# A change to a kernel

A Trainium2 kernel in raw Bass. Each change is traced through the code before it is run; then its result is given, and at the end why.

## The inputs

From the reference program:

~~~python
D_MODEL = 1024
BATCH = 1
SEQ = 512
DEPTH = 2
N_MIXERS = 2
ROPE_THETA = 500000.0
RMS_EPS = 1e-6
Q_BLOCK = 128
MLA_HEADS = 16
MLA_NOPE = 128
MLA_ROPE = 64
MLA_V = 128
MLA_QK = MLA_NOPE + MLA_ROPE
MLA_Q_LORA = 384
MLA_KV_LORA = 256
MLA_IN = MLA_Q_LORA + MLA_KV_LORA + MLA_ROPE + MLA_HEADS * MLA_V
NSA_HEADS = 16
NSA_GROUPS = 4
NSA_HPG = NSA_HEADS // NSA_GROUPS
NSA_DK = 96
NSA_DV = 64
NSA_ROT = NSA_DK // 4
CMP_LEN = 32
CMP_STRIDE = 16
SEL_LEN = 64
N_SELECT = 16
WINDOW = 512
NSA_Q_BLOCK = 64
SEL_FORCE = 1e4
NSA_SIZES = (NSA_HEADS * NSA_DK,
             NSA_GROUPS * NSA_DK, NSA_GROUPS * NSA_DV,
             NSA_GROUPS * NSA_DK, NSA_GROUPS * NSA_DV,
             NSA_GROUPS * NSA_DK, NSA_GROUPS * NSA_DV,
             3 * NSA_HEADS, NSA_HEADS * NSA_DV)
NSA_IN = sum(NSA_SIZES)
kernel_name = "hybrid_mla_nsa_gated_trunk"
_drawn_inputs = setup_inputs
def setup_inputs(seed: int = 0) -> dict:
    key = jax.random.key(seed)
    k = jax.random.split(key, 24)
    n_mla = (DEPTH + N_MIXERS - 1) // N_MIXERS
    n_nsa = (DEPTH + N_MIXERS - 2) // N_MIXERS
    def dense(kk, shape):
        return jax.random.normal(kk, shape, jnp.float32) * shape[-2] ** -0.5
    def gain(kk, shape):
        return 1.0 + 0.05 * jax.random.normal(kk, shape, jnp.float32)
    x = jax.random.normal(k[0], (BATCH, SEQ, D_MODEL), jnp.float32)
    offsets = jax.random.randint(k[1], (BATCH, 1), 0, 1024, dtype=jnp.int32)
    positions = offsets + jnp.arange(SEQ, dtype=jnp.int32)[None, :]
    return {
        "x": x,
        "positions": positions,
        "norm_g": gain(k[2], (DEPTH, D_MODEL)),
        "mla_w_in": dense(k[3], (n_mla, D_MODEL, MLA_IN)),
        "mla_g_cq": gain(k[4], (n_mla, MLA_Q_LORA)),
        "mla_w_uq": dense(k[5], (n_mla, MLA_Q_LORA, MLA_HEADS * MLA_QK)),
        "mla_g_ckv": gain(k[6], (n_mla, MLA_KV_LORA)),
        "mla_w_ukv": dense(k[7], (n_mla, MLA_KV_LORA, MLA_HEADS * (MLA_NOPE + MLA_V))),
        "mla_g_q": gain(k[8], (n_mla, MLA_QK)),
        "mla_g_k": gain(k[9], (n_mla, MLA_QK)),
        "mla_w_out": dense(k[10], (n_mla, MLA_HEADS * MLA_V, D_MODEL)),
        "nsa_w_in": dense(k[11], (n_nsa, D_MODEL, NSA_IN)),
        "nsa_g_q": gain(k[12], (n_nsa, NSA_DK)),
        "nsa_g_k": gain(k[13], (n_nsa, 3, NSA_DK)),
        "nsa_pe_k": 0.02 * jax.random.normal(k[14], (n_nsa, CMP_LEN, NSA_DK), jnp.float32),
        "nsa_w1_k": dense(k[15], (n_nsa, CMP_LEN * NSA_DK, NSA_DK)),
        "nsa_w2_k": dense(k[16], (n_nsa, NSA_DK, NSA_DK)),
        "nsa_pe_v": 0.02 * jax.random.normal(k[17], (n_nsa, CMP_LEN, NSA_DV), jnp.float32),
        "nsa_w1_v": dense(k[18], (n_nsa, CMP_LEN * NSA_DV, NSA_DV)),
        "nsa_w2_v": dense(k[19], (n_nsa, NSA_DV, NSA_DV)),
        "nsa_w_out": dense(k[20], (n_nsa, NSA_HEADS * NSA_DV, D_MODEL)),
    }
def setup_inputs(seed=0):
    import zlib
    import numpy as np
    out = dict(_drawn_inputs(seed))
    spreads = {}
    factors = {'norm_g': 3.798,
     'mla_g_cq': 8.0,
     'mla_g_ckv': 7.961,
     'mla_g_q': 8.0,
     'mla_g_k': 8.0,
     'nsa_g_q': 8.0,
     'nsa_g_k': 8.0,
     'nsa_pe_k': 8.0,
     'nsa_pe_v': 64.0}
    for name, (base, spread) in spreads.items():
        noise = np.random.default_rng([zlib.crc32(name.encode()), seed]).standard_normal(out[name].shape)
        drawn = base * np.exp(spread * noise) if base else spread * noise
        out[name] = __import__('jax').numpy.asarray(drawn.astype(out[name].dtype))
    for name, factor in factors.items():
        out[name] = (out[name] * factor).astype(out[name].dtype)
    return out
~~~

## The kernel

This version passes the check below. Parts that the changes do not touch are left out, as marked.

~~~python
from contextlib import ExitStack
import numpy as np
import concourse.bass as bass
from concourse import mybir
F32 = mybir.dt.float32
F32R = mybir.dt.float32r
BF16 = mybir.dt.bfloat16
I32 = mybir.dt.int32
ACT = mybir.ActivationFunctionType
ALU = mybir.AluOpType
AX = mybir.AxisListType
P = 128
# ... lines 13 to 46 left out
KP = 4
# ... lines 48 to 55 left out
        self.eng, self.sem, self.n, self.base = eng, sem, 0, 0
# ... lines 57 to 70 left out
def trunk(nc, x, positions, inv_freq, norm_g, mla_w_in, mla_g_cq, mla_w_uq, mla_g_ckv, mla_w_ukv,
          mla_g_q, mla_g_k, mla_w_out, nsa_w_in, nsa_g_q, nsa_g_k, nsa_pe_k, nsa_w1_k, nsa_w2_k,
          nsa_pe_v, nsa_w1_v, nsa_w2_v, nsa_w_out, out):
    with ExitStack() as whole:
        names = set()
        def sem(name):
            assert name not in names
            names.add(name)
            return whole.enter_context(nc.semaphore(name))
# ... lines 80 to 108 left out
        KB = 1024
# ... lines 110 to 120 left out
        with ExitStack() as layer:
            z_sb = at_slab("z_sb", 0, [P, NT, ZZ])
            with ExitStack() as ctx:
# ... lines 124 to 130 left out
                negmax = place("negmax", 21 * KB + 128, [P, 2, NT])
                rowsum = place("rowsum", 21 * KB + 160, [P, 2, NT])
                rinv = place("rinv", 21 * KB + 192, [P, NT])
                ms_q = place("ms_q", 21 * KB + 224, [P, NT, 2])
                ms_k = place("ms_k", 21 * KB + 256, [P, NT])
                h_hi = place("h_hi", 22 * KB, [P, DM // P, SEQ], F32R)
                h_lo = place("h_lo", 38 * KB, [P, DM // P, SEQ], F32R)
                qn = place("qn", 22 * KB, [P, QRING, 2, WIDE])
                kv_sb = place("kv_sb", 38 * KB, [P, 4 * NT, WKV])
                c_sb = place("c_sb", 54 * KB, [P, NT, CC])
                junk_x = place("junk_x", 65 * KB, [P, DM])
                junk_c = place("junk_c", 69 * KB, [P, CQ])
                rot_pe = place("rot_pe", 71 * KB, [P, 4, NT, HALF0])
                pos_i = place("pos_i", 75 * KB, [P, NT + 1], I32)
                pos_f = place("pos_f", 75 * KB + 32, [P, NT + 1])
                freq = place("freq", 75 * KB + 64, [P, FREQS])
                ang = place("ang", 76 * KB, [P, (NT + 1) * FREQS])
                turns = place("turns", 77 * KB, [P, (NT + 1) * FREQS])
                red = place("red", 78 * KB, [P, (NT + 1) * FREQS])
                quarter = place("quarter", 79 * KB, [P, (NT + 1) * FREQS])
                g_rows = place("g_rows", 80 * KB, [32, P])
                warm = place("warm", 81 * KB, [P, P])
                zeros = place("zeros", 82 * KB, [P, NT * NC])
                HALF, NZ = CW // 2, ZZ // CW
                h_sum = [(place(f"h_sum_hi{n}", (80 + 8 * n) * KB, [P, KP, HALF], F32R),
                          place(f"h_sum_lo{n}", (84 + 8 * n) * KB, [P, KP, HALF], F32R)) for n in range(3)]
                h_part = [place(f"h_part{n}", (84 + 8 * n) * KB, [P, KP, HALF]) for n in range(3)]
                h_sum4 = place("h_sum4", 65 * KB, [P, KP, HALF])
                w_diff = place("w_diff", 76 * KB, [P, KP, HALF])
                wh_first = place("wh_first", 54 * KB, [P, KQ * WQ + KKV * WKV])
                qkT_hi = [place(f"qkT_hi{a}", (54 + 8 * a) * KB, [P, 4, SEQ], F32R) for a in range(2)]
                qkT_lo = [place(f"qkT_lo{a}", (70 + 8 * a) * KB, [P, 3, SEQ], F32R) for a in range(2)]
                kn = place("kn", 86 * KB, [P, QRING, WIDE])
                rot = place("rotq", 92 * KB, [P, 4, 2, HALF0])
                sq_junk = place("sq_junk", 93 * KB, [P, 2 * QK + NOPE])
                below = [place(f"below{a}", (76 + 8 * a) * KB, [P, SEQ]) for a in range(2)]
                prob = place("prob", 95 * KB, [P, 2, SEQ])
                probT = place("probT", 99 * KB, [P, 2, SEQ])
                pos_loaded, gains_loaded, rows_loaded, clear = (sem(n) for n in (
                    "pos_loaded", "gains_loaded", "rows_loaded", "clear"))
                x_in = [sem(f"x_in{t}") for t in range(NT)]
                made, g_turned, g_copied, x_turned, h_hi_made, h_lo_made = (sem(n) for n in (
                    "made", "g_turned", "g_copied", "x_turned", "h_hi_made", "h_lo_made"))
                table_ready, angle_step, x_squared, r_made = (sem(n) for n in (
                    "table_ready", "angle_step", "x_squared", "r_made"))
                a_landed = [sem(f"a_landed{s}") for s in range(2)]
                a_hi, a_lo, a_lo0, a_used, a_done, c_left = (sem(n) for n in (
# ... lines 178 to 184 stand in the diff
                head_w = lambda b: b[:, :, :].rearrange("p k c -> p (k c)")[:, 0:KQ * WQ + KKV * WKV]
                wh_hi, wh_lo = [head_w(b) for b in w_hi], [head_w(b) for b in w_lo]
                wh_raw = lambda p: (wh_first, head_w(w_raw[0]), head_w(w_raw[1]))[min(p, 2)]
                score_bank, pt_bank, o_bank = [bank[0], bank[1]], bank[2], bank[3]
                x_bank = [bank[6], bank[7]]
                wq_landed, wq_hi_made, wq_ready = sem("wq_landed"), sem("wq_hi_made"), sem("wq_ready")
                wk_landed, wk_hi_made, wk_ready = sem("wk_landed"), sem("wk_hi_made"), sem("wk_ready")
                q_done, q_squares, q_factors, q_scaled, q_rotated = (sem(n) for n in (
                    "q_done", "q_squares", "q_factors", "q_scaled", "q_rotated"))
                kv_done, k_squares, kv_out, k_factors, k_scaled, k_rotated = (sem(n) for n in (
                    "kv_done", "k_squares", "kv_out", "k_factors", "k_scaled", "k_rotated"))
                x_free = sem("x_free")
                x_done, x_hi = sem("x_done"), sem("x_hi")
                s_done, max_done, exp_done = sem("s_done"), sem("max_done"), sem("exp_done")
                t_done, pt_ready, pv_done, o_free = sem("t_done"), sem("pt_ready"), sem("pv_done"), sem("o_free")
                dve_sem, pool_sem = sem("dve_o_mla"), sem("pool_o_mla")
                SLOTS0, KV0, T0 = H * NT, -8, -4
                q_at = {KV0 + m if m < NT else 2 * m - 10: m for m in range(H // 2 * NT)}
                q_tile = q_at.get
                q_of = lambda m: bank[(4, 0, 3, 2)[m]] if m < NT else bank[4]
                kv_of = lambda m: bank[1] if m < 2 * NT and m % 2 else bank[5]
                k_tile = lambda s: s - KV0 if 0 <= s - KV0 < SLOTS0 else None
                x_tile = lambda s: s - T0 if 0 <= s - T0 < SLOTS0 else None
                q_weights = lambda s: (s + 12) // 8 if (s + 12) % 8 == 0 and (s + 12) // 8 < H // 2 else None
                k_weights = lambda s: (s + 10) // 4 if (s + 10) % 4 == 0 and (s + 10) // 4 < H else None
                wq_of = lambda w, k: w[:, k * WQ:(k + 1) * WQ]
                wkv_of = lambda w, k: w[:, KQ * WQ + k * WKV:KQ * WQ + (k + 1) * WKV]
                chunks = [(0, CC // 2), (CC // 2, CC // 2)] + [(CC + c * CW, CW) for c in range(ZZ // CW)]
                NCC = 2
                NB = 7 * NZ
                LATENT_AT = (8, 11, 13, 15, 17)
                at_raw = lambda r, c: w_raw[r][:, :, c * HALF:(c + 1) * HALF]
                in_ring = lambda ring, i: ring[i % 4 // 2][:, :, i % 2 * HALF:(i % 2 + 1) * HALF]
                w_block = [at_raw(0, 0), at_raw(0, 0), w_diff[:, :, :], at_raw(0, 1), at_raw(1, 0), at_raw(1, 1),
                           w_diff[:, :, :]]
                is_diff = lambda b: b in (1, 2, 3, 6)
                diffs = lambda i: 4 * (i // 7) + (0, 1, 2, 3, 3, 3, 4)[i % 7]
                h_half = lambda k, t: (h_hi[:, k * KP:(k + 1) * KP, t * HALF:(t + 1) * HALF],
                                       h_lo[:, k * KP:(k + 1) * KP, t * HALF:(t + 1) * HALF])
                h_block = [h_half(0, 0), h_sum[0], h_sum[1], h_sum[2], h_half(1, 0), h_half(0, 1), h_half(1, 1)]
                z_bank = lambda i: bank[i % 4 if i < NB - 2 else (3, 2)[i - NB + 2]]
                bank_user = lambda i: i - 4 if i < NB - 2 else i - (3, 5)[i - NB + 2]
                Z_STEPS = 7
                two = lambda b: b[:, :].rearrange("p (t c) -> p t c", t=2)
                def z_at(q, t, c):
                    return z_sb[:, 2 * t:2 * t + 2, q * CW + c * HALF:q * CW + (c + 1) * HALF]
                w_rows = mla_w_in[0].rearrange("(k p) c -> p k c", p=P)
# ... lines 232 to 284 left out
                def sparse_attention():
# ... lines 286 to 577 left out
                    def gpsimd(pool):
                        o = Order(pool, pool_s)
                        def w_low(g):
                            pool.wait_ge(w_hi_made, g + 1)
                            nc.gpsimd.tensor_tensor(w_lo[g % 2][:, :, :], w_raw[g % 2][:, :, :],
                                                    w_hi[g % 2][:, :, :].bitcast(F32), ALU.subtract).then_inc(w_lo_made, 1)
# ... lines 584 to 595 left out
                    def vector(dve):
                        o = Order(dve, dve_s)
                        def low(n):
                            dve.wait_ge(q_hi, n + 1)
                            nc.vector.tensor_tensor(qT_lo[n % 2][:, :], x_bank[0:DK, :], qT_hi[n % 2][0:DK, :].bitcast(F32),
                                                    ALU.subtract).then_inc(q_lo, 1)
# ... lines 602 to 613 left out
                        def compressed_max(n):
# ... lines 615 to 621 left out
                            nc.vector.tensor_tensor(c_s[:, :, :], c_s[:, :, :],
                                                    c_max[:, :].unsqueeze(2).to_broadcast([P, NT, NC]),
                                                    ALU.subtract).then_inc(c_shift, 1)
# ... lines 625 to 655 left out
                        def o_low(k):
                            dve.wait_ge(o1_hi_made, k + 1)
                            nc.vector.tensor_tensor(o_lo[k][:, :], turn_bank[k % 2][:, :], o_hi[k][:, :].bitcast(F32),
                                                    ALU.subtract).then_inc(o1_lo_made, 1)
# ... lines 660 to 808 left out
                def _(pe):
# ... lines 810 to 826 left out
                                   start=kt == 0, stop=kt == 2 * KP - 1)
                    def turn_latent(k):
                        if k == 0:
                            pe.wait_ge(c_left, NCC * NT)
                        if k >= 4:
                            pe.wait_ge(c_lo_made, k - 3)
                        for t in range(NT):
                            last = nc.tensor.transpose(bank[4 + k % 4][:, t * P:(t + 1) * P],
                                                       c_sb[:, t, k * P:(k + 1) * P], ident[:, :])
                        last.then_inc(c_turned, 1)
                    pe.wait_ge(a_lo0, 1)
                    for k in range(KP):
                        pe.wait_ge(h_lo_made, k + 1)
                        for t in range(NT):
                            if k == 0 and t:
                                pe.wait_ge(h_lo_made, t + 1)
                            last = product(0, t, k)
                    last.then_inc(a_used, 1)
                    pe.wait_ge(a_lo, 1)
                    for t in range(NT):
                        for k in range(KP, 2 * KP):
                            if t == 0:
                                pe.wait_ge(h_lo_made, k + 1)
                            last = product(0, t, k)
                        last.then_inc(a_done, 1)
                    for j in range(2):
                        pe.wait_ge(a_lo, 2 + j)
                        for t in range(NT):
                            if j == 0:
                                pe.wait_ge(c_left, t + 1)
                            for k in range(KP):
                                last = product(1, t, j * KP + k)
                            if j:
                                last.then_inc(a_done, 1)
                        if j == 0:
                            last.then_inc(a_used, 1)
                    def bank_left(i):
                        q, b = i // 7, i % 7
                        if b == 0:
                            pe.wait_ge(z_copied, q + 1)
                        else:
                            pe.wait_ge(z_sum, Z_STEPS * q + (2, 1, 4, 5, 6, 7)[b - 1])
                    def z_product(q, b):
                        i = 7 * q + b
                        pe.wait_ge(z_lo, i + 1)
                        if q == 0 and b < 4:
# ... lines 873 to 882 stand in the diff
                            tok = slice(t * P, (t + 1) * P)
                            for k in range(KP):
                                last = mm3(nc, dst[:, t * HALF:(t + 1) * HALF], (a[0][:, k, tok], a[1][:, k, tok]),
                                           (hi[:, k, :], lo[:, k, :]), start=k == 0, stop=k == KP - 1)
                        last.then_inc(z_used, 1)
                    def project_q(m):
                        p, t = m // NT, m % NT
                        if t == 0:
                            pe.wait_ge(wq_ready, p + 1)
                        if m == 0:
                            pe.wait_ge(c_lo_made, KQ + KKV)
                        if 0 < m < NT:
                            pe.wait_ge(z_sum, Z_STEPS * NZ - (3, 1, 0)[m - 1])
                        if m == NT:
                            pe.wait_ge(q_scaled, 1)
                        if m > NT:
                            pe.wait_ge(q_scaled, m)
                        tok = slice(t * P, (t + 1) * P)
                        for k in range(KQ):
                            last = mm3(nc, q_of(m)[:, 0:WQ], (c_hi[:, k, tok], c_lo[:, k, tok]),
                                       (wq_of(wh_hi[p % 2], k), wq_of(wh_lo[p % 2], k)), start=k == 0, stop=k == KQ - 1)
                        last.then_inc(q_done, 1)
                    def project_kv(m):
                        n, t = m // NT, m % NT
                        if t == 0:
                            pe.wait_ge(wk_ready, n + 1)
                        if m == 0:
                            pe.wait_ge(c_lo_made, KQ + KKV)
                        if m == 1:
                            pe.wait_ge(z_sum, Z_STEPS * NZ - 2)
                        if 2 <= m <= 2 * NT:
                            pe.wait_ge(kv_out, m - 1)
                        if m > 2 * NT:
                            pe.wait_ge(kv_out, m)
                        tok = slice(t * P, (t + 1) * P)
                        for k in range(KKV):
                            last = mm3(nc, kv_of(m)[:, 0:WKV], (c_hi[:, KQ + k, tok], c_lo[:, KQ + k, tok]),
                                       (wkv_of(wh_hi[n % 2], k), wkv_of(wh_lo[n % 2], k)), start=k == 0, stop=k == KKV - 1)
                        last.then_inc(kv_done, 1)
                    def turn(m):
                        n, t = m // NT, m % NT
                        mq = n // 2 * NT + t
                        pe.wait_ge(q_rotated, mq + 1)
                        pe.wait_ge(k_rotated, m + 1)
                        pe.wait_ge(k_scaled, m + 1)
                        if m > 1:
# ... lines 929 to 1151 left out
                def _(act):
# ... lines 1153 to 1169 left out
                    def sum_hi(n):
                        act.wait_ge(s_made, n + 1)
                        if n < 3:
                            nc.scalar.activation(h_sum[n][0][:, :, :], h_part[n][:, :, :], ACT.Copy).then_inc(s_hi, 1)
                        else:
                            act.wait_ge(a_done, NT * NCC)
                            nc.scalar.activation(h_half(0, 1)[0], h_sum4[:, :, :], ACT.Copy).then_inc(s_hi, 1)
# ... lines 1177 to 1443 left out
                            block_hi(2)
                            sum_hi(3)
                        block_hi(p + 3)
                        if p == NB:
                            kv_stats(0)
                            q_stats(0)
                            split_kv(1)
                            split_q(1)
                        elif p:
                            z_leave(p - 1)
                        if 4 <= p < 4 + 3 * NT:
                            c_square(p - 4)
                        if p in LATENT_AT:
                            k = LATENT_AT.index(p)
                            act.wait_ge(c_turned, k + 1)
                            nc.scalar.activation(c_hi[:, k, :], bank[4 + k % 4][:, :], ACT.Copy,
                                                 scale=g_c[:, k:k + 1]).then_inc(c_hi_made, 1)
                    slots(step)
                    first_high, attend = sparse_scalar(act)
                    middle()
                    attend()
                @block.gpsimd
                def _(pool):
                    oa = Order(pool, pool_a)
                    nc.gpsimd.memset(pos_i[:, :], 0)
                    nc.gpsimd.memset(g_rows[:, :], 0.0).then_inc(clear, 1)
                    nc.gpsimd.memset(minus_half[:, :], -0.5)
                    oa.link(nc.gpsimd.memset(zeros[:, :], 0.0))
                    z = zeros[:, 0:P]
                    nc.gpsimd.affine_select(out=ident[:, :], in_=z, compare_op=ALU.not_equal, fill=1.0,
                                            base=0, pattern=[[-1, P]], channel_multiplier=1).then_inc(made, 1)
                    nc.gpsimd.affine_select(out=identb[:, :], in_=z, compare_op=ALU.not_equal, fill=1.0,
                                            base=0, pattern=[[-1, P]], channel_multiplier=1)
                    nc.gpsimd.memset(band[:, 0:SEQ - P], 0.0)
                    nc.gpsimd.affine_select(out=causal, in_=z, compare_op=ALU.is_ge, fill=NEG,
                                            base=0, pattern=[[-1, P]], channel_multiplier=1)
                    nc.gpsimd.affine_select(out=cmask[:, :, :], in_=z.rearrange("p (i n) -> p i n", n=NC),
                                            compare_op=ALU.is_ge, fill=NEG, base=-(LCMP - 1),
                                            pattern=[[P, NT], [-STRIDE, NC]], channel_multiplier=1
                                            ).then_inc(made, 1)
                    def lo(g):
                        pool.wait_ge(a_hi, g + 1)
                        width = chunks[g // 2][1]
                        nc.gpsimd.tensor_tensor(w_lo[g % 2][:, :, 0:width], w_raw[g % 2][:, :, 0:width],
                                                w_hi[g % 2][:, :, 0:width].bitcast(F32), ALU.subtract).then_inc(a_lo, 1)
                    lo(1)
# ... lines 1490 to 1495 stand in the diff
                    oa.link(nc.gpsimd.tensor_tensor(ms_c[:, :, 1:2], ms_c[:, :, 1:2], minus_half[:, 0:NT].unsqueeze(2),
                                                    ALU.pow))
                    nc.gpsimd.tensor_tensor(ms_c[:, :, 0:1], ms_c[:, :, 1:2], ms_c[:, :, 1:2], ALU.mult).then_inc(c_factor, 1)
                    pool.wait_ge(c_factor, 1)
                    pool.wait_ge(kpe_step, 4)
                    o = Order(pool, pool_sem)
                    pool.wait_ge(z_used, NB)
                    nc.gpsimd.memset(qkT_lo[0][ROPE:P, 2, :].bitcast(F32), 0.0)
                    o.link(nc.gpsimd.memset(qkT_lo[1][ROPE:P, 2, :].bitcast(F32), 0.0))
                    def q_factor(m):
                        pool.wait_ge(q_squares, m + 1)
                        at = ms_q[:, m % NT, :]
                        o.link(nc.gpsimd.tensor_tensor(at, at, kpe_ms[:, m % NT, 0:1].to_broadcast([P, 2]), ALU.add))
                        nc.gpsimd.tensor_tensor(at, at, minus_half[:, 0:2], ALU.pow).then_inc(q_factors, 1)
                    def k_factor(m):
                        t = m % NT
                        pool.wait_ge(k_squares, m + 1)
                        at = ms_k[:, t:t + 1]
                        o.link(nc.gpsimd.tensor_scalar(at, at, ms_c[:, t, 0:1], kpe_ms[:, t, 1:2], ALU.mult, ALU.add))
                        nc.gpsimd.tensor_tensor(at, at, minus_half[:, 0:1], ALU.pow).then_inc(k_factors, 1)
                        pool.wait_ge(k_factors, m + 1)
                        nc.gpsimd.tensor_tensor(kn[:, m % QRING, 0:2 * ROPE].rearrange("p (c d) -> p c d", c=2),
                                                kpe_sb[:, t:t + 1, :].to_broadcast([P, 2, ROPE]),
                                                at.unsqueeze(1).to_broadcast([P, 2, ROPE]), ALU.mult).then_inc(k_rotated, 1)
                    def rotate(m):
                        t = m % NT
                        pool.wait_ge(q_scaled, m + 1)
                        q = qn[:, m % QRING, :, :]
                        x1, x2 = q[:, :, ROPE:ROPE + HALF0], q[:, :, ROPE + HALF0:2 * ROPE]
                        both = lambda d0: q[:, :, 0:2 * ROPE].rearrange("p h (c d) -> p h c d", c=2)[:, :, :, d0:d0 + HALF0]
                        twice = lambda r: rot[:, r].unsqueeze(2).to_broadcast([P, 2, 2, HALF0])
                        cos = tcos[:, t, 0:HALF0].unsqueeze(1).to_broadcast([P, 2, HALF0])
                        sin = tsin[:, t, 0:HALF0].unsqueeze(1).to_broadcast([P, 2, HALF0])
                        nc.gpsimd.tensor_tensor(rot[:, 0], x1, cos, ALU.mult)
                        nc.gpsimd.tensor_tensor(rot[:, 1], x2, sin, ALU.mult)
                        nc.gpsimd.tensor_tensor(rot[:, 2], x2, cos, ALU.mult)
                        o.link(nc.gpsimd.tensor_tensor(rot[:, 3], x1, sin, ALU.mult))
                        nc.gpsimd.tensor_tensor(both(0), twice(0), twice(1), ALU.subtract)
                        nc.gpsimd.tensor_tensor(both(HALF0), twice(2), twice(3), ALU.add).then_inc(q_rotated, 1)
                        pool.wait_ge(q_rotated, m + 1)
                    def step(s):
                        if k_tile(s) is not None:
                            k_factor(k_tile(s))
                        if (q_tile(s - 1) or 0) >= NT - 1:
                            rotate(q_tile(s - 1))
                        if q_tile(s) is not None:
# ... lines 1542 to 1544 left out
                    def mid_low(g):
                        pool.wait_ge(m_hi, g + 1)
                        width = mid[g][3]
                        nc.gpsimd.tensor_tensor(w_lo[g % 2][:, :, 0:width], w_raw[g % 2][:, :, 0:width],
                                                w_hi[g % 2][:, :, 0:width].bitcast(F32), ALU.subtract).then_inc(m_lo, 1)
# ... lines 1550 to 1577 left out
                    nc.gpsimd.tensor_tensor(w_lo[0][:, :, :], w_raw[0][:, :, :], w_hi[0][:, :, :].bitcast(F32),
                                            ALU.subtract).then_inc(w_lo_made, 1)
                    sparse_gpsimd(pool)
                @block.vector
                def _(dve):
# ... lines 1583 to 1586 left out
                    nc.vector.tensor_tensor(w_lo[0][:, :, 0:CC // 2], w_raw[0][:, :, 0:CC // 2],
                                            w_hi[0][:, :, 0:CC // 2].bitcast(F32), ALU.subtract).then_inc(a_lo0, 1)
                    dve.wait_ge(g_copied, 1)
                    for k in range(DM // P):
                        dve.wait_ge(h_hi_made, k + 1)
                        nc.vector.scalar_tensor_tensor(h_lo[:, k, :], bank[k][:, :], g_x[0][:, k:k + 1],
                                                       h_hi[:, k, :].bitcast(F32), ALU.mult,
                                                       ALU.subtract).then_inc(h_lo_made, 1)
                    dve.wait_ge(pos_loaded, 16 * (2 + G))
                    oa.link(nc.vector.tensor_copy(pos_f[:, :], pos_i[:, :]))
                    for t in range(NT + 1):
                        last = nc.vector.tensor_scalar(ang[:, t * FREQS:(t + 1) * FREQS], freq[:, :],
                                                       pos_f[:, t:t + 1], None, ALU.mult)
                    oa.link(last)
                    oa.link(nc.vector.tensor_scalar(turns[:, :], ang[:, :], 1 / TWO_PI, ROUND, ALU.mult, ALU.add))
                    oa.link(nc.vector.tensor_scalar(turns[:, :], turns[:, :], -ROUND, None, ALU.add))
                    oa.link(nc.vector.scalar_tensor_tensor(ang[:, :], turns[:, :], -C1, ang[:, :], ALU.mult, ALU.add))
                    oa.link(nc.vector.scalar_tensor_tensor(ang[:, :], turns[:, :], -C2, ang[:, :], ALU.mult, ALU.add))
                    oa.link(nc.vector.scalar_tensor_tensor(ang[:, :], turns[:, :], -C3, ang[:, :], ALU.mult, ALU.add))
                    pi = float(np.nextafter(np.float32(np.pi), np.float32(0)))
                    oa.link(nc.vector.tensor_scalar(red[:, :], ang[:, :], pi, -pi, ALU.min, ALU.max))
                    oa.link(nc.vector.scalar_tensor_tensor(quarter[:, :], red[:, :], -1.0, red[:, :], ALU.mult, ALU.max))
                    nc.vector.tensor_scalar(quarter[:, :], quarter[:, :], -1.0, float(np.pi / 2), ALU.mult,
                                            ALU.add).then_inc(table_ready, 1)
                    dve.wait_ge(gains_loaded, 16 * 6)
                    nc.vector.tensor_scalar(gq0[:, :], gq0[:, :], float(QK) ** -0.5, None, ALU.mult)
                    nc.vector.tensor_scalar(gq1[:, :], gq1[:, :], float(DK) ** -0.5, None, ALU.mult)
                    dve.wait_ge(r_made, 1)
                    oz = Order(dve, dve_z)
                    def lo(g):
                        dve.wait_ge(a_hi, g + 1)
                        width = chunks[g // 2][1]
                        nc.vector.tensor_tensor(w_lo[g % 2][:, :, 0:width], w_raw[g % 2][:, :, 0:width],
                                                w_hi[g % 2][:, :, 0:width].bitcast(F32), ALU.subtract).then_inc(a_lo, 1)
                    def c_leave(n, t):
                        c0, width = chunks[n]
                        dve.wait_ge(a_done, NT * n + t + 1)
                        nc.vector.tensor_scalar(c_sb[:, t, c0:c0 + width], bank[t][:, 0:width], ms_x[:, t:t + 1],
                                                None, ALU.mult).then_inc(c_left, 1)
                    def whole(dst, k, t):
                        hi_half, lo_half = h_half(k, t)
                        return nc.vector.tensor_tensor(dst, hi_half.bitcast(F32), lo_half.bitcast(F32), ALU.add)
                    def by_gain(dst, t, other, op):
                        for k in range(KP):
                            last = nc.vector.scalar_tensor_tensor(dst[:, k, :], bank[KP + k][:, t * HALF:(t + 1) * HALF],
                                                                  g_x[0][:, KP + k:KP + k + 1], other[:, k, :],
                                                                  ALU.mult, op)
# ... lines 1634 to 1640 stand in the diff
                            nc.vector.tensor_tensor(h_half(0, 1)[1], h_sum4[:, :, :], h_half(0, 1)[0].bitcast(F32),
                                                    ALU.subtract).then_inc(s_lo, 1)
                    def h_sums():
                        s1, s2, s3 = (h_part[n][:, :, :] for n in range(3))
                        oz.link(whole(s3, 0, 1))
                        by_gain(s1, 1, s3, ALU.add).then_inc(s_made, 1)
                        oz.link(whole(w_diff[:, :, :], 0, 0))
                        dve.wait_ge(s_made, 1)
                        nc.vector.tensor_tensor(s2, s1, w_diff[:, :, :], ALU.subtract).then_inc(s_made, 1)
                        nc.vector.tensor_tensor(s3, w_diff[:, :, :], s3, ALU.subtract).then_inc(s_made, 1)
                        dve.wait_ge(s_made, 3)
                        by_gain(h_sum4, 0, s2, ALU.subtract).then_inc(s_made, 1)
                        dve.wait_ge(s_made, 4)
                    def block_lo(i):
                        if i >= NB:
                            return
                        dve.wait_ge(z_hi, i + 1)
                        nc.vector.tensor_tensor(in_ring(w_lo, i), w_block[i % 7], in_ring(w_hi, i).bitcast(F32),
                                                ALU.subtract).then_inc(z_lo, 1)
                    def w_difference(i):
                        q, b = i // 7, i % 7
                        if i >= NB or not is_diff(b):
                            return
                        if b == 1:
                            dve.wait_ge(z_lo, i)
                        if b == 2:
                            dve.wait_ge(a_landed[1], 16 * (NCC + q + 1))
                        if b > 1:
                            dve.wait_ge(t_made, diffs(i) - 1)
                        minuend = {1: at_raw(0, 1), 2: at_raw(1, 1), 3: at_raw(1, 1), 6: at_raw(1, 0)}[b]
                        subtrahend = {1: at_raw(0, 0), 2: at_raw(0, 0), 3: at_raw(0, 1), 6: w_diff[:, :, :]}[b]
                        nc.vector.tensor_tensor(w_block[b], minuend, subtrahend, ALU.subtract).then_inc(t_made, 1)
                    def z_sums(p):
                        q, b = p // 7, p % 7
                        acc, done = two(z_bank(p)), lambda n: dve.wait_ge(z_sum, Z_STEPS * q + n)
                        z11, z12, z21, z22 = (z_at(q, t, c) for t in range(2) for c in range(2))
                        if b >= 2:
                            dve.wait_ge(z_used, p + 1)
                        if b == 2:
                            dve.wait_ge(z_copied, q + 1)
                            nc.vector.tensor_tensor(z21, acc, z11, ALU.add).then_inc(z_sum, 1)
                            done(1)
                            nc.vector.tensor_tensor(z12, two(z_bank(p - 1)), z21, ALU.add).then_inc(z_sum, 1)
                        if b == 3:
                            done(2)
                            nc.vector.tensor_tensor(z22, acc, z12, ALU.add).then_inc(z_sum, 1)
                            nc.vector.tensor_tensor(z21, acc, z21, ALU.add).then_inc(z_sum, 1)
                        if b == 4:
                            nc.vector.tensor_tensor(z11, acc, z11, ALU.add).then_inc(z_sum, 1)
                        if b == 5:
                            done(3)
                            nc.vector.tensor_tensor(z12, acc, z12, ALU.add).then_inc(z_sum, 1)
                        if b == 6:
                            done(4)
                            nc.vector.tensor_tensor(z21, acc, z21, ALU.add).then_inc(z_sum, 1)
                    for t in range(NT - 1):
                        c_leave(0, t)
                    lo(2)
                    c_leave(0, NT - 1)
                    lo(3)
                    h_sums()
                    sum_lo(0)
                    block_lo(0)
# ... lines 1704 to 1715 stand in the diff
                    def keys_rotate():
                        ok = Order(dve, kpe_step)
                        pe_in = c_sb[:, :, CQ + CKV:CC]
                        ok.link(nc.vector.tensor_tensor(pe_in, pe_in, gk0[:, 0:ROPE].unsqueeze(1).to_broadcast([P, NT, ROPE]),
                                                        ALU.mult))
                        dve.wait_ge(tables_done, 1)
                        x1, x2 = pe_in[:, :, 0:HALF0], pe_in[:, :, HALF0:ROPE]
                        cos, sin = tcos[:, 0:NT, 0:HALF0], tsin[:, 0:NT, 0:HALF0]
                        nc.vector.tensor_tensor(rot_pe[:, 0], x1, cos, ALU.mult)
                        nc.vector.tensor_tensor(rot_pe[:, 1], x2, sin, ALU.mult)
                        nc.vector.tensor_tensor(rot_pe[:, 2], x2, cos, ALU.mult)
                        ok.link(nc.vector.tensor_tensor(rot_pe[:, 3], x1, sin, ALU.mult))
                        nc.vector.tensor_tensor(kpe_sb[:, :, 0:HALF0], rot_pe[:, 0], rot_pe[:, 1], ALU.subtract)
                        ok.link(nc.vector.tensor_tensor(kpe_sb[:, :, HALF0:ROPE], rot_pe[:, 2], rot_pe[:, 3], ALU.add))
                        nc.vector.tensor_scalar(kpe_ms[:, :, 1:2], kpe_ms[:, :, 1:2], EPS, None, ALU.add).then_inc(kpe_step, 1)
                    def c_low(k):
                        dve.wait_ge(c_hi_made, k + 1)
                        nc.vector.scalar_tensor_tensor(c_lo[:, k, :], bank[4 + k % 4][:, :], g_c[:, k:k + 1],
                                                       c_hi[:, k, :].bitcast(F32), ALU.mult,
                                                       ALU.subtract).then_inc(c_lo_made, 1)
                    o = Order(dve, dve_sem)
                    def split_q(p):
                        dve.wait_ge(wq_hi_made, p + 1)
                        nc.vector.tensor_tensor(wh_lo[p % 2][:, 0:KQ * WQ], wh_raw(p)[:, 0:KQ * WQ],
                                                wh_hi[p % 2][:, 0:KQ * WQ].bitcast(F32), ALU.subtract).then_inc(wq_ready, 1)
                    def split_kv(n):
                        dve.wait_ge(wk_hi_made, n + 1)
                        nc.vector.tensor_tensor(wh_lo[n % 2][:, KQ * WQ:], wh_raw(n)[:, KQ * WQ:],
                                                wh_hi[n % 2][:, KQ * WQ:].bitcast(F32), ALU.subtract).then_inc(wk_ready, 1)
                    def scale_q(m):
                        dve.wait_ge(q_factors, m + 1)
                        for c in range(2):
                            last = nc.vector.scalar_tensor_tensor(qn[:, m % QRING, c, ROPE:WIDE], q_of(m)[:, c * QK:(c + 1) * QK],
                                                                  ms_q[:, m % NT, c:c + 1], gq0[:, :], ALU.mult, ALU.mult)
                        last.then_inc(q_scaled, 1)
                    def rotate(m):
                        dve.wait_ge(q_scaled, m + 1)
                        q = qn[:, m % QRING, :, :]
                        x1, x2 = q[:, :, ROPE:ROPE + HALF0], q[:, :, ROPE + HALF0:2 * ROPE]
                        both = lambda d0: q[:, :, 0:2 * ROPE].rearrange("p h (c d) -> p h c d", c=2)[:, :, :, d0:d0 + HALF0]
                        twice = lambda r: rot[:, r].unsqueeze(2).to_broadcast([P, 2, 2, HALF0])
                        cos = tcos[:, m, 0:HALF0].unsqueeze(1).to_broadcast([P, 2, HALF0])
                        sin = tsin[:, m, 0:HALF0].unsqueeze(1).to_broadcast([P, 2, HALF0])
                        nc.vector.tensor_tensor(rot[:, 0], x1, cos, ALU.mult)
                        nc.vector.tensor_tensor(rot[:, 1], x2, sin, ALU.mult)
                        nc.vector.tensor_tensor(rot[:, 2], x2, cos, ALU.mult)
                        o.link(nc.vector.tensor_tensor(rot[:, 3], x1, sin, ALU.mult))
                        nc.vector.tensor_tensor(both(0), twice(0), twice(1), ALU.subtract)
# ... lines 1764 to 1771 left out
                    def low(m):
# ... lines 1773 to 1776 left out
                        nc.vector.tensor_tensor(lo[:, 0:2, at], whole_src[:, 0:4:2, :], hi[:, 0:4:2, at].bitcast(F32),
                                                ALU.subtract)
                        nc.vector.tensor_tensor(hi[ROPE:P, 1, at], src[ROPE:P, P:2 * P], hi[ROPE:P, 1, at].bitcast(F32),
                                                ALU.subtract)
                        nc.vector.tensor_tensor(lo[0:ROPE, 2, at], src[0:ROPE, 3 * P:4 * P], hi[0:ROPE, 3, at].bitcast(F32),
                                                ALU.subtract).then_inc(x_free, 1)
# ... lines 1783 to 1804 left out
                    def o_low(k):
                        dve.wait_ge(o_hi_made, k + 1)
                        nc.vector.tensor_tensor(o_lo[:, k, :], bank[4 + k % 4][:, :], o_hi[:, k, :].bitcast(F32),
                                                ALU.subtract).then_inc(o_lo_made, 1)
# ... lines 1809 to 1854 left out
                    def x1_low(k):
                        dve.wait_ge(h1_hi_made, k + 1)
                        nc.vector.scalar_tensor_tensor(h1_lo[:, k, :], bank[4 + k % 4][:, :], g_x[1][:, k:k + 1],
                                                       h1_hi[:, k, :].bitcast(F32), ALU.mult,
                                                       ALU.subtract).then_inc(h1_lo_made, 1)
# ... lines 1860 to 1894 left out
                    def k_low(u):
                        dve.wait_ge(kt_hi, u + 1)
                        nc.vector.tensor_tensor(kT_lo[:, u // G, u % G, :], bank[4 + u % G][0:DK, :],
                                                kT_hi[0:DK, u // G, u % G, :].bitcast(F32), ALU.subtract).then_inc(kt_lo, 1)
                    def kc_low():
                        dve.wait_ge(kt_hi, 2 * G + 1)
                        nc.vector.tensor_tensor(kcT[:, 1, :, :], bank[4][0:DK, 0:P].rearrange("p (g n) -> p g n", g=G),
                                                kcT[:, 0, :, :].bitcast(F32), ALU.subtract).then_inc(kt_lo, 1)
# ... lines 1903 to 1930 left out
                    def rotate1(n):
                        a1, a2, ro = halves(n)
                        dve.wait_ge(multiplied1, n + 1)
                        nc.vector.tensor_tensor(a1, ro[0], ro[1], ALU.subtract)
# ... lines 1935 to 1973 left out
~~~

## The check

Each version is built for the chip and then run in the instruction-level simulator with its race detector on. The run must end, and the outputs must be finite and agree with the reference within bounds. A version can fail by a data race, a semaphore race, a deadlock, NaN or inf, wrong values, a read of memory that it has not written, or a refusal by the build. The simulator fills memory that was never written with NaN and refuses most reads of bytes that still belong to an earlier tile. The race detector takes semaphore waits and drains, with what follows from them, as order. Queue order serves between TensorE's matmuls and transposes, except in the row-tile case below; on another engine it does not order a compute instruction's write after an earlier compute instruction's read, whatever the distance. It also counts as data races, when nothing orders them, two engines on one PSUM bank and 32-partition quadrant, reads included; two matmuls from different row tiles of one tiling mode into one bank and quadrant; and two Pool instructions in which different Q7 cores both read or both write the same 16 partitions, the cores being counted from each operand's start partition. A wait on an engine's compute instruction covers its earlier compute instructions. Most reads of SBUF or PSUM bytes last written under another tensor's name are refused, padding included.

## Change 1, to the kernel above

~~~diff
--- before.py
+++ after.py
@@ -178,7 +178,7 @@
                     "a_hi", "a_lo", "a_lo0", "a_used", "a_done", "cx_left"))
                 c_squared, c_factor, c_turned, c_hi_made, c_lo_made = (sem(n) for n in (
                     "c_squared", "c_factor", "c_turned", "c_hi_made", "c_lo_made"))
-                s_made, s_hi, s_lo = sem("s_made"), sem("s_hi"), sem("s_lo")
+                s_made, s_hi, s_lo, s_below = sem("s_made"), sem("s_hi"), sem("s_lo"), sem("s_below")
                 t_made, z_hi, z_lo, z_used, z_copied, z_sum, dve_z = (sem(n) for n in (
                     "t_made", "z_hi", "z_lo", "z_used", "z_copied", "z_sum", "dve_z"))
                 kpe_step, pool_a, tables_done = sem("kpe_step"), sem("pool_a"), sem("tables_done")
@@ -873,10 +873,12 @@
                             pe.wait_ge(c_left, NT + b + 1)
                         else:
                             bank_left(bank_user(i))
-                        if q == 0 and 1 <= b <= 3:
-                            pe.wait_ge(s_lo, b)
+                        if q == 0 and b == 1:
+                            pe.wait_ge(s_lo, 1)
+                        if q == 0 and 2 <= b <= 3:
+                            pe.wait_ge(s_below, b - 1)
                         if q == 0 and b == 5:
-                            pe.wait_ge(s_lo, 4)
+                            pe.wait_ge(s_lo, 2)
                         a, dst = h_block[b], z_bank(i)
                         hi, lo = in_ring(w_hi, i), in_ring(w_lo, i)
                         for t in range(2):
@@ -1490,6 +1492,12 @@
                     pool.wait_ge(x_squared, NT)
                     oa.link(nc.gpsimd.tensor_scalar(ms_x[:, :], ms_x[:, :], EPS, None, ALU.add))
                     nc.gpsimd.tensor_tensor(ms_x[:, :], ms_x[:, :], minus_half[:, 0:NT], ALU.pow).then_inc(r_made, 1)
+                    def sum_low(n):
+                        pool.wait_ge(s_hi, n + 1)
+                        nc.gpsimd.tensor_tensor(h_sum[n][1][:, :, :], h_part[n][:, :, :],
+                                                h_sum[n][0][:, :, :].bitcast(F32), ALU.subtract).then_inc(s_below, 1)
+                    sum_low(1)
+                    sum_low(2)
                     pool.wait_ge(c_squared, 3 * NT)
                     oa.link(nc.gpsimd.tensor_scalar(ms_c[:, :, :], ms_c[:, :, :], EPS, None, ALU.add))
                     nc.gpsimd.tensor_scalar(kpe_ms[:, :, 0:1], ms_c[:, :, 0:1], EPS, None, ALU.mult)
@@ -1634,7 +1642,7 @@
                         return last
                     def sum_lo(n):
                         dve.wait_ge(s_hi, n + 1)
-                        if n < 3:
+                        if n == 0:
                             nc.vector.tensor_tensor(h_sum[n][1][:, :, :], h_part[n][:, :, :],
                                                     h_sum[n][0][:, :, :].bitcast(F32), ALU.subtract).then_inc(s_lo, 1)
                         else:
@@ -1704,12 +1712,10 @@
                     c_leave(1, 0)
                     w_difference(1)
                     c_leave(1, 1)
-                    sum_lo(1)
                     c_leave(1, 2)
                     block_lo(1)
                     w_difference(2)
                     c_leave(1, 3)
-                    sum_lo(2)
                     block_lo(2)
                     w_difference(3)
                     sum_lo(3)
~~~

### Trace

1. Hunks, in order.
   - Semaphores: `s_below` is created beside `s_made`, `s_hi`, `s_lo`.
   - PE `z_product`, q = 0: b = 1 waits `s_lo` 1, b = 2 waits `s_below` 1, b = 3 waits `s_below` 2, and b = 5 waits `s_lo` 2 where it waited 4.
   - Pool: `sum_low(1)` and `sum_low(2)` are added between the `r_made` increment and `wait_ge(c_squared, 3 * NT)`. They read `h_part[n]` and `h_sum[n][0]`, and write `h_sum[n][1]`.
   - DVE `sum_lo`: the h_sum branch is taken for n == 0 only; otherwise the h_sum4 branch runs.
   - DVE sequence: the calls `sum_lo(1)` and `sum_lo(2)` are removed; `sum_lo(0)` and `sum_lo(3)` stay.

2. Semaphore counts. `s_lo` now receives one increment from `sum_lo(0)` and one from `sum_lo(3)`, so it ends at 2. PE's waits 1 and 2 match these. `s_below` receives one from `sum_low(1)` and one from `sum_low(2)`; block 2 uses `h_sum[1]` and waits 1, block 3 uses `h_sum[2]` and waits 2. `h_block[5]` is `h_half(0, 1)`, whose low half `sum_lo(3)` writes, and `s_lo` 2 covers it. Could `s_lo` 1 be met by `sum_lo(3)`? Both are on DVE with `sum_lo(0)` issued first, and the Trainium skill's PSUM page calls the VectorE queue strict FIFO. The counts agree.

3. Branch of `sum_lo(3)`. With n = 3 the test `n == 0` is false, so the else branch writes `h_half(0, 1)[1]` from `h_sum4` after `s_hi` ≥ 4. That is the old behaviour.

4. Operands on Pool. All three are SBUF, fp32 with an F32R output, in the form of Pool's `lo(g)`. No PSUM is touched. Inputs and output start at partition 0, so each core works on its own 16 partitions. `h_sum[n][0]` is written by ACT under that name and read by bitcast; `h_part[n]` is written by DVE under its own name and read under it. Legal.

5. Can Pool stall everything at its new waits? It needs `s_hi` 2 and 3. The next work behind it is the latent factor, which waits `c_squared` 12. ACT issues `c_square(p - 4)` for p from 4 to 15, after the slot in which `sum_hi(3)` stands. Pool's `lo(1)`, `made` and `r_made` are all issued before the new waits. DVE's `wait_ge(r_made, 1)` therefore clears and `h_sums` can run. No printed line makes `sum_hi(1)` or `sum_hi(2)` need a later Pool instruction; the ACT lines 1177 to 1443 are left out. No cycle is seen.

6. Addresses. `h_sum4` at 65 KB and `w_diff` at 76 KB do not overlap the triples. For n = 1: `h_sum_hi1` at 88 KB, `h_sum_lo1` at (84 + 8) = 92 KB, and `h_part1` at (84 + 8) = 92 KB. For n = 2: high at 96 KB, low and part both at 100 KB. So the low half is written in place over the part. Each Pool write of `h_sum[n][1]` destroys `h_part[n]`, and every reader of `h_part[n]` must be finished first.

7. Readers of `h_part[2]` (s3). DVE reads it in `by_gain(s1, 1, s3, ALU.add)`, then in `tensor_tensor(s3, w_diff, s3)`, which is `s_made` increment 3. ACT reads it in `sum_hi(2)` after `s_made` 3. Pool writes after `s_hi` ≥ 3, which follows ACT's read, which follows DVE's third increment and everything before it on DVE. Closed for n = 2.

8. Readers of `h_part[1]` (s2). It is written by `tensor_tensor(s2, s1, w_diff, ALU.subtract)`, increment 2. ACT reads it in `sum_hi(1)` after `s_made` ≥ 2. A further DVE reader follows: after `dve.wait_ge(s_made, 3)`, `by_gain(h_sum4, 0, s2, ALU.subtract)` issues four `scalar_tensor_tensor` instructions with `other[:, k, :]` = s2, and the last increments `s_made` to 4.
   Does Pool's `sum_low(1)` wait for those? It waits only `s_hi` ≥ 2. The chain behind that is `sum_hi(1)`, then `s_made` ≥ 2. Increment 2 comes before the four reads, so this chain leaves them uncovered. Before the change the writer was DVE, and `dve.wait_ge(s_made, 4)` at the end of `h_sums` stood between the reads and `sum_lo(1)`. Pool has no such wait.

9. Could ACT supply the order another way? `sum_hi(1)` would have to stand behind an ACT wait on something DVE does after `h_sums`. `sum_hi(3)` waits `s_made` 4 but is too late: it is after `s_hi` 2 on the queue. `block_hi(1)` presumably needs the difference from `w_difference(1)`, issued after `h_sums`; were it ahead of `sum_hi(1)`, its wait would cover the reads. Those ACT lines are left out. What is printed shows `block_hi(2)` directly before `sum_hi(3)`, and the old DVE order was `sum_lo(0)`, `block_lo(0)`, `sum_lo(1)`, `block_lo(1)`, `sum_lo(2)`, `block_lo(2)`. An ACT order that mirrors it puts `sum_hi(1)` before `block_hi(1)`, behind only `block_hi(0)`, whose raw input needs no DVE difference. That order leaves the race open. It is an inference, not a printed line.

10. Does `sum_hi(0)` or `block_hi(0)` help? `sum_hi(0)` waits `s_made` 1. Reusing `w_hi[0]` for block 0 needs PE's second `a_used`, which follows `c_left` 4, and `c_leave(0, NT - 1)` is issued before `h_sums`. Neither covers the fourth `s_made` increment.

11. Timing and values. The read of s2 for k = 0 to 3 starts right after increment 3, while ACT copies s2 and Pool then subtracts into it. Were Pool early, `h_sum4` would take a tiny low part in place of s2. The detector takes only waits and drains as order, so timing does not help.

12. Remaining places. PE reads `h_sum[1][1]` and `h_sum[2][1]` after `s_below`. Pool's `qkT_lo` memsets wait `z_used` NB. `sum_lo(0)` overwrites `h_part[0]` after DVE's own `s_made` 4 wait. Nothing else opens.

13. Weighing. The only fault found is `sum_low(1)` on Pool overwriting 92 KB to 96 KB while DVE's `by_gain(h_sum4, 0, s2, ...)` may still be reading it, with `s_hi` ≥ 2 reaching back only to `s_made` 2. It falls away only if unseen ACT lines put a post-`h_sums` wait ahead of `sum_hi(1)`. The forecast is a data race.

Verdict before the run: it fails with a data race (chance of passing: 29 in 100).

### Result

The version failed with a data race.

~~~text
RaceCondition: Single-core race (core 0)
READ(h_part1_93) without proper synchronization with prior op WRITE(h_sum_lo1_89) which is Pool instruction #18, but this READ is only synchronized with Pool instructions through #17.
Prior Instruction I-8979 :  PL TensorTensor wait:S[s_hi]>=2 out=[dt.float32r@h_sum_lo1_89_set:[[1024, 128], [1, 1024]]] in=[dt.float32@h_part1_93_set:[[1024, 128], [1, 1024]], dt.float32@h_sum_hi1_88_set:[[1024, 128], [1, 1024]]] op=AluOpType.subtract  update:S[s_below]++1
Current Instruction I-10132 : DVE TensorScalarPtr wait:S[s_made]>=3 out=[dt.float32@h_sum4_95_set:[[1024, 128], [1, 256]]] in=[dt.float32@bank4_set:[[512, 128], [1, 256]], dt.float32@g_cols_set+4:[[32, 128], [1, 1]], dt.float32@h_part1_93_set:[[1024, 128], [1, 256]]] op0=AluOpType.mult reverse0=False op1=AluOpType.subtract reverse1=False apply_transpose=False is_tensor_scalar_addr=False is_scalar_tensor_tensor=True is_tensor_tensor_scan=False negate_second_output=False 
~~~

## Trying a fix

Step 8 found this: Pool #18 is `sum_low(1)`, which waits `s_hi` 2 and writes `h_sum_lo1` over `h_part1`; the DVE reader of `s2` waits `s_made` 3. The repair must order that write after `s_made` 4, the increment on the last of those reads.

~~~diff
--- before.py
+++ after.py
@@ -1497,4 +1497,5 @@
                         nc.gpsimd.tensor_tensor(h_sum[n][1][:, :, :], h_part[n][:, :, :],
                                                 h_sum[n][0][:, :, :].bitcast(F32), ALU.subtract).then_inc(s_below, 1)
+                    pool.wait_ge(s_made, 4)
                     sum_low(1)
                     sum_low(2)
~~~

The fourth `s_made` increment sits on the last `by_gain` instruction that reads `s2`, so the wait covers all four reads, and `s_made` ends at 4. What `h_sums` needs from Pool (`made`, `lo(1)` and `r_made` among it) is issued earlier, so no cycle arises. The remaining risk is an order that DVE's removed waits on `s_hi` 2 and 3 used to supply to left-out lines; the printed reuses look covered by other waits. Chance of passing: 90 in 100.

The patched version passed the check.

The run confirms that `pool.wait_ge(s_made, 4)` orders Pool's write behind all four DVE reads, and that DVE's removed waits on `s_hi` left no gap that the check finds; the patched version was not run on a chip. It cures the fault and keeps both subtractions on Pool. It gives up any overlap of `sum_low(1)`, and of `sum_low(2)` queued behind it, with those reads. `sum_low(2)` had its order already, by step 7.

## Why change 1 failed

The deciding rule comes from the check's text: only semaphore waits, drains and what follows from them count as order between engines. Before the change, DVE's own `dve.wait_ge(s_made, 4)` at the end of `h_sums` protected these bytes. The Trainium skill's architecture page calls unsynchronized access to the same memory a real hazard, so a chip is exposed; whether its timing ever gives wrong values was not run.

The trace in hindsight. The forecast was right. Steps 6 and 8 decided it, and both hold. Recounted: `s_lo` ends at 2, `s_below` at 2 and `s_made` at 4; the n = 2 pair stands at 100 KB; `c_square` runs for p from 4 to 15. Step 9 rested on left-out ACT lines and guessed the place of `sum_hi(1)`; the result settles the doubt that mattered, since no unseen ACT wait ordered the pair. Step 5's absence of a cycle also leaned on those lines, and the run of the patched version, which ended, bears it out.

To carry over. When an in-place subtraction moves from the engine that also reads its input to another engine, list every reader of the overwritten bytes and check that the new engine's waits reach past the last one, not only past the producer and one reader.
